# A change to a kernel

A Trainium2 kernel in raw Bass. Each change is traced through the code before it is run; then its result is given, and at the end why.

## The inputs

From the reference program:

~~~python
D_MODEL = 1024
BATCH = 1
SEQ = 1024
DEPTH = 4
DEC_BATCH = 8
DEC_SEQ = 1
PAST_LEN = 1024
PAGE_SIZE = 128
N_MIXERS = 3
N_RET = (DEPTH + 2) // 3
N_DIFF = (DEPTH + 1) // 3
N_LRU = DEPTH // 3
RET_HEADS = 4
RET_DK = 256
RET_DV = 512
RET_QK = RET_HEADS * RET_DK
RET_V = RET_HEADS * RET_DV
RET_CHUNK = 128
DIFF_HEADS = 8
DIFF_DK = 64
DIFF_DV = 2 * DIFF_DK
DIFF_QK = DIFF_HEADS * 2 * DIFF_DK
DIFF_V = DIFF_HEADS * DIFF_DV
Q_BLOCK = 128
LRU_WIDTH = 1536
LRU_BLOCKS = 12
LRU_BW = LRU_WIDTH // LRU_BLOCKS
CONV_W = 4
LRU_C = 8.0
NORM_EPS = 1e-6
kernel_name = 'hybrid_ret_diffattn_rglru_step'
~~~

The reference program's inputs, by name, type and shape:

~~~text
x_prompt: float32 [1, 1024, 1024]
x_sample: float32 [8, 1, 1024]
state_ret: float32 [2, 8, 4, 256, 512]
cache_k: float32 [1, 80, 128, 8, 128]
cache_v: float32 [1, 80, 128, 8, 128]
page_table: int32 [8, 8]
state_lru_h: float32 [1, 8, 1536]
state_lru_conv: float32 [1, 8, 3, 1536]
norm_g: float32 [4, 1024]
ret_w_in: float32 [2, 1024, 6144]
ret_w_out: float32 [2, 2048, 1024]
diff_w_in: float32 [1, 1024, 4096]
diff_q_gain: float32 [1, 64]
diff_k_gain: float32 [1, 64]
diff_lam_q1: float32 [1, 64]
diff_lam_k1: float32 [1, 64]
diff_lam_q2: float32 [1, 64]
diff_lam_k2: float32 [1, 64]
diff_sub_gain: float32 [1, 128]
diff_w_out: float32 [1, 1024, 1024]
lru_w_in: float32 [1, 1024, 3072]
lru_conv_w: float32 [1, 4, 1536]
lru_conv_b: float32 [1, 1536]
lru_wa: float32 [1, 12, 128, 128]
lru_ba: float32 [1, 1536]
lru_wx: float32 [1, 12, 128, 128]
lru_bx: float32 [1, 1536]
lru_lambda: float32 [1, 1536]
lru_w_out: float32 [1, 1536, 1024]
~~~

## The kernel

This version passes the check below. Parts that the changes do not touch are left out, as marked.

~~~python
from contextlib import ExitStack
import math
import numpy as np
import concourse.bass as bass
from concourse import mybir
P = 128
D_MODEL = 1024
SEQ = 1024
NS = 8
T = SEQ + NS
KT = D_MODEL // P
CHUNKS = [(0, 384), (384, 384), (768, 264)]
# ... lines 13 to 17 left out
RH, RDK, RDV = 4, 256, 512
# ... lines 19 to 21 left out
RET_UNITS = RH * RU_IN + RU_OUT
DH, DV = 8, 128
PAGES = 8
LAM_INIT = 0.8 - 0.6 * math.exp(-0.3 * 1)
DIFF_IN, DIFF_OUT = 32, 8
LRU_W, LRU_B = 1536, 12
LRU_IN, LRU_OUT = 24, 16
# ... lines 29 to 33 left out
AX = mybir.AxisListType
# ... lines 35 to 56 left out
        self.eng, self.sem, self.n, self.off = eng, sem, 0, 0
# ... lines 58 to 62 left out
        self.at, self.per = self.n, per
        self.off = (i - start) * per
    def done(self, rounds):
        assert self.n - self.at == self.per, (self.n - self.at, self.per)
        self.n = self.at + self.per * rounds
        self.off = 0
class Pos:
    def __init__(self, base, i=0, per=0):
        self.base, self.i, self.per = base, i, per
    def at(self, k):
        return self.base + k if self.per == 0 else self.i * self.per + (self.base + k)
    def half(self, k):
        return (self.base + k) // 2 if self.per == 0 else self.i * (self.per // 2) + (self.base + k) // 2
class Arena:
    def __init__(self, ap, size):
        self.ap, self.size, self.at = ap, size, 0
    def take(self, *shape):
        n = int(np.prod(shape))
        assert self.at + n <= self.size, f"arena: {self.at + n} of {self.size}"
        v = self.ap[:, self.at:self.at + n]
        self.at += n
        names = "abcd"[:len(shape)]
        if len(shape) > 1:
            kw = {names[i]: shape[i] for i in range(1, len(shape))}
            v = v.rearrange(f"p ({' '.join(names)}) -> p {' '.join(names)}", **kw)
        return v
UNIT_AT = [0, RET_UNITS, RET_UNITS + DIFF_IN + DIFF_OUT, RET_UNITS + DIFF_IN + DIFF_OUT + LRU_IN + LRU_OUT]
# ... lines 90 to 94 left out
def trunk(nc, A, LAYERS=4):
    ctx = ExitStack()
    with ctx:
        def sb(name, shape, dt=F32):
            return ctx.enter_context(nc.sbuf_tensor(name, shape, dt))
        def sem(name):
            return ctx.enter_context(nc.semaphore(name))
# ... lines 102 to 107 left out
        ident, ones = sb("ident", [P, P]), sb("ones", [P, P])
# ... lines 109 to 141 left out
        def hold(eng, x):
            eng.sem_inc(held[x], 1)
# ... lines 144 to 149 left out
        def split_hi(act, unit, raw, j, kt=KT):
# ... lines 151 to 153 left out
        def split_lo(pool, unit, j, kt=KT):
            pool.wait_ge(w_hi, unit.at(j) + 1)
            pool.tensor_tensor(Wl[:, j % 2, 0:kt * P], wraw[:, j % 2, 0:kt * P],
                               Wh[:, j % 2, 0:kt * P].bitcast(F32), ALU.subtract).then_inc(w_lo, 1)
            pool.wait_ge(w_lo, unit.at(j) + 1)
            pool.sem_inc(raw_free, 1)
        def unit_bank(j, c):
            return bank[(j + c) % 2]
        def unit_chunk(pe, unit, j, c, f, kt=KT, ks=None, new_h=False):
# ... lines 163 to 201 left out
        def norm_pe(pe, layer, c):
# ... lines 203 to 207 left out
            nc.tensor.matmul(NB[:, 0:w], ones[:, :], ss[:, c0:c0 + w], start=True, stop=True).then_inc(nrm_ps, 1)
# ... lines 209 to 261 left out
        def residual_dve(dve, unit, j, m, c, final, sqb, sqn):
# ... lines 263 to 266 left out
            nc.vector.tensor_tensor(x, unit_bank(j, c)[:, 0:w], x, ALU.add).then_inc(unit_ev, 1)
# ... lines 268 to 277 left out
        al = arena()
# ... lines 279 to 285 left out
        def input_sp(sp):
            sp.sem_inc(raw_free, CR)
# ... lines 288 to 338 left out
        def input_dve(dve, ch):
            nc.vector.memset(ones[:, :], 1.0).then_inc(const_ms, 1)
# ... lines 341 to 401 left out
        al = arena()
# ... lines 403 to 449 left out
        CREDITS = [(x, 1) for x in (r_tr, r_te, r_sc, r_sd, r_qd, r_o, r_st, r_su, r_sq, r_rs, r_on,
# ... lines 451 to 454 left out
        def done(n):
            return n + 2
        def ret_sp(sp, lay):
# ... lines 458 to 464 left out
            def value_rows(h, bs):
                n8, ntr = Pos(8 * RH * j_, h, 8), Pos(RTR * RH * j_, h, RTR)
                if 0 in bs:
# ... lines 468 to 470 left out
                    sp.wait_ge(r_vst, Pos(RH * j_, h, 1).at(0) * 16 + 16)
                for b in bs:
                    if b >= 4:
                        sp.wait_ge(r_sn, done(n8.at(b - 4)))
                    sp.dma_start(vbr[:, b % 4, :], v_d[b:b + 1, :].to_broadcast([P, RDV])).then_inc(r_vld[b % 4], 16)
# ... lines 476 to 629 left out
        def ret_pe(pe, lay):
            f = FILL_AT[lay]
            with pe.Fori(0, RH) as h:
                unit, raw, n1, n8, ntr = ret_places(lay, h)
                for s in range(36):
# ... lines 635 to 691 left out
                    if t == 10:
                        pe.wait_ge(r_fs, done(n1.at(0)))
                        for d in range(4):
                            last = nc.tensor.matmul(SC[:, 160:160 + NS], ones[:, :], sq_s[:, d, :], start=(d == 0),
                                                    stop=(d == 3))
                        last.then_inc(r_fin, 1)
        def ret_act(act, lay):
            j_ = lay // 3
            with act.Fori(0, RH) as h:
                unit, raw, n1, n8, ntr = ret_places(lay, h)
                n2, n4, n6 = (Pos(x * RH * j_, h, x) for x in (2, 4, 6))
                for s in range(36):
# ... lines 704 to 726 left out
                    for b in (range(4) if s == 12 else [t] if 4 <= t < NS else []):
                        act.wait_ge(r_sst[b % 4], n2.at(b // 4) * 16 + 16)
# ... lines 729 to 732 left out
                    if 0 <= t - 2 < NBLK:
                        r = t - 2
                        act.wait_ge(r_tr, done(ntr.at(18 + r)))
                        act.wait_ge(r_on_st[r % 2], n4.at(r // 2) * 16 + 16)
# ... lines 737 to 746 left out
                    if 0 <= t - 1 < NS:
                        b = t - 1
                        act.wait_ge(r_hc, n1.at(0) * 16 + 16)
                        act.wait_ge(r_sld[b % 4], n2.at(b // 4) * 16 + 16)
# ... lines 751 to 770 left out
        def ret_dve(dve, ch, lay):
            with dve.Fori(0, RH) as h:
                unit, raw, n1, n8, ntr = ret_places(lay, h)
                n2 = Pos(2 * RH * (lay // 3), h, 2)
                ch.loop(h, 0, RCH)
                for s in range(36):
# ... lines 777 to 793 left out
                    if 0 <= t - 1 < NBLK:
# ... lines 795 to 800 left out
                        else:
                            dve.wait_ge(r_su, prior(n8.at(r)))
                            nc.vector.scalar_tensor_tensor(St[:, 0, :], St[:, 0, :], gamC, SB0[:, :], ALU.mult, ALU.add)
                            nc.vector.scalar_tensor_tensor(St[:, 1, :], St[:, 1, :], gamC, SB1[:, :], ALU.mult,
                                                           ALU.add).then_inc(r_su, 1)
# ... lines 806 to 808 left out
                    if 0 <= t < NBLK:
# ... lines 810 to 813 left out
                        nc.vector.tensor_tensor(qdT[:, t % 2, :, :], qT[:, :, t * P:(t + 1) * P],
                                                qdec.rearrange("p (x n) -> p x n", x=1).to_broadcast([P, 2, P]),
                                                ALU.mult).then_inc(r_qd, 1)
                    if 0 <= t - 1 < NS:
                        b = t - 1
                        dve.wait_ge(r_vld[b % 4], n2.at(b // 4) * 16 + 16)
                        dve.wait_ge(r_sg, done(n8.at(b)))
                        for x in range(2):
                            last = nc.vector.scalar_tensor_tensor(sring[:, b % 4, x, :], vbr[:, b % 4, :],
                                                                  kT[:, x, SEQ + b:SEQ + b + 1], sring[:, b % 4, x, :],
                                                                  ALU.mult, ALU.add)
# ... lines 825 to 830 left out
                    if t == 11:
                        dve.wait_ge(r_fin, done(n1.at(0)))
                        rsqrt(dve, ch, SC[:, 160:160 + NS], 1.0 / RDV, rs_s[:, :], nt)
                        nc.vector.tensor_tensor(so[:, :, :], so[:, :, :],
                                                rs_s[:, :].rearrange("p (x n) -> p x n", x=1).to_broadcast([P, 4, NS]),
                                                ALU.mult).then_inc(r_fo, 1)
            ch.done(RH)
        def ret_pool(pool, lay):
            with pool.Fori(0, RH) as h:
                unit = Pos(UNIT_AT[lay], h, RU_IN)
                for j in range(RU_IN):
                    split_lo(pool, unit, j + 1)
        PG = PAGES * P
        TX = SEQ + P
        al = arena()
# ... lines 846 to 851 left out
        kring, vring = al.take(2, PG), al.take(2, PG)
        prod = al.take(TX)
        dgst = al.take(2, WMAX)
# ... lines 855 to 860 stand in the diff
        lamv = sc2[:, 0, 0, 0:256].rearrange("p (a d) -> p a d", a=4)
        lam2, negl = al.take(2), al.take(1)
        ptab = al.take(NS * PAGES)
        ppk = al.take(3 * NS)
        assert A["cache_k"].shape[1] <= 128 and PAGES <= 9
        rsk, rsn, ktmp = al.take(18), al.take(18), al.take(2, 18)
        stok, sbt = al.take(2, PAGES, NS), al.take(PAGES)
        pTs = al.take(9 * NS)
# ... lines 869 to 876 left out
        DTR, DOB = bank[4], bank[5]
# ... lines 878 to 880 left out
        d_tr, d_te = sem("d_tr"), sem("d_te")
        d_kn = sem("d_kn")
        d_qs = sem("d_qs")
        d_t3, d_ns, d_nr, d_nn, d_ng = (sem(x) for x in ("d_t3", "d_ns", "d_nr", "d_nn", "d_ng"))
        d_qst, d_qb = sem("d_qst"), sem("d_qb")
# ... lines 886 to 891 stand in the diff
        d_o, d_sq, d_rs, d_on = sem("d_o"), sem("d_sq"), sem("d_rs"), sem("d_on")
        d_th = sem("d_th")
        d_gst, d_ost = sems("d_gst", 2), sems("d_ost", 2)
# ... lines 895 to 901 stand in the diff
        SLABS = {5: [0], 6: [1, 2], 7: [3, 4], 8: [5], 9: [6, 7]}
# ... lines 903 to 909 stand in the diff
            for s in range(12):
                if attn:
                    out += [("V", x) for x in V_AT.get(s, [])]
                if attn and 1 <= s <= 8:
                    out += [("B", s - 1, x) for x in range((s - 1) // 4 + 1)]
                if proj:
# ... lines 916 to 922 stand in the diff
        class Round:
            def __init__(self, i, proj, attn, dyn):
                uses = diff_uses(proj, attn)
                self.i, self.proj, self.attn = i, proj, attn
                def pos(base, per):
                    return Pos(base, i, per) if dyn else Pos(base + per * i)
                self.unit = pos(UNIT_AT[1], 4)
                self.n1, self.n2, self.n3, self.n4, self.n8 = (pos(0, x) for x in (1, 2, 3, 4, 8))
                self.p1, self.p4, self.p8, self.p16 = (pos(-x, x) for x in (1, 4, 8, 16))
                self.base = Pos(DN0 - DN, i, DN) if dyn else Pos(0 if i == 0 else DN0 + (i - 1) * DN)
                self.tr = lambda *use: self.base.at(uses.index(use))
        def diff_rounds(eng, body, ch=None):
            body(Round(0, True, False, False))
            with eng.Fori(1, DH) as i:
                if ch is not None:
                    ch.loop(i, 1, DCH_PER)
                body(Round(i, True, True, True))
            if ch is not None:
                ch.done(DH - 1)
            body(Round(DH, False, True, False))
        def diff_sp(sp):
            win, wout = A["diff_w_in"][0], A["diff_w_out"][0]
            def weights(h, j):
                load_w(sp, Pos(RAW_AT[1], h, 4), j, w_block(win, 0, KT, h * P + COLS[j] * D_MODEL))
            def slab(cache, ring, ld, used, n8, h, b):
                sp.wait_ge(used, n8.at(b) + 1)
                hold(sp, "sp")
                for p in range(PAGES):
# ... lines 951 to 957 left out
            def query_rows(r):
                sp.wait_ge(d_qs, done(r.n2.at(0)))
                sp.dma_start(q_d, qtk[0:NS, SEQ:TX]).then_inc(d_qst, 16)
                sp.wait_ge(d_qst, r.n1.at(0) * 16 + 16)
                sp.dma_start(qb[:, :, :].rearrange("p b d -> p (b d)"),
                             q_d.rearrange("(a b) d -> a (b d)", a=1).to_broadcast([P, NS * P])).then_inc(d_qb, 16)
            def body(r, last_proj=False):
                i = r.i
                for what, x in (("V", 0), ("V", 1), ("K", 0), ("K", 1), ("W", 2), ("V", 2), ("W", 3), ("V", 3), ("V", 4), ("V", 5), ("V", 6), ("N", 0), ("V", 7), ("Q", 0), ("K", 2), ("K", 3), ("K", 4), ("K", 5), ("K", 6), ("N", 1), ("K", 7)):
                    if what == "V" and r.attn:
                        slab(A["cache_v"], vring, d_vld, d_vu, r.p8, i - 1, x)
                    if what == "K" and r.proj:
                        slab(A["cache_k"], kring, d_kld, d_ku, r.n8, i, x)
                    if what == "Q" and r.proj:
                        query_rows(r)
                    if what == "W" and r.proj:
                        weights(i, x)
                    if what == "N" and r.proj and not last_proj:
                        weights(i + 1, x)
                    if what == "N" and last_proj:
                        load_w(sp, Pos(RAW_AT[1] + 32), x, w_block(wout, 0, KT, x * P))
# ... lines 979 to 986 left out
            sp.dma_start(gqb, A["diff_q_gain"].to_broadcast([P, 64])).then_inc(d_ld, 16)
            sp.dma_start(gkb, A["diff_k_gain"].to_broadcast([P, 64])).then_inc(d_ld, 16)
            for x, name in enumerate(("diff_lam_q1", "diff_lam_k1", "diff_lam_q2", "diff_lam_k2")):
                sp.dma_start(lamv[:, x, :], A[name].to_broadcast([P, 64])).then_inc(d_ld, 16)
# ... lines 991 to 993 left out
            body(Round(0, True, False, False))
            with sp.Fori(1, DH - 1) as i:
                body(Round(i, True, True, True))
            body(Round(DH - 1, True, True, False), True)
            body(Round(DH, False, True, False))
            out_sp(sp, 1, wout, UNIT_AT[1] + 32, RAW_AT[1] + 32, [(4, 0)], diff_stage_wait, loaded=2,
                   after=lru_setup_sp if LAYERS > 2 else None)
        def diff_stage_wait(sp, lay):
            for x in range(2):
                sp.wait_ge(d_gst[x], 16 * DH * (2 - x) + 16)
                sp.wait_ge(d_ost[x], 16 * 4 * DH + 16)
            for x in (d_kst, d_vst, d_sst):
                sp.wait_ge(x, 16 * DH + 16)
            sp.wait_ge(d_rows, 32 * DH + 16)
            sp.wait_ge(d_sfo, done(DH - 1))
            sp.wait_ge(d_te, done(DN0 + (DH - 1) * DN + len(diff_uses(False, True)) - 1))
        def diff_pe(pe):
            def body(r):
                def bank_free(*use):
                    pe.wait_ge(d_te, prior(r.tr(*use)))
                def scores(t):
                    pe.wait_ge(d_mx, prior(r.p16.at(2 * t)))
                    W = (t + 1) * P
                    for a in range(0, W, 512):
                        e = min(W, a + 512)
                        for m in range(2):
                            last = nc.tensor.matmul(SSC[m][:, a:e], qf[64 * m:64 * m + 64, t * P:(t + 1) * P],
                                                    kf[64 * m:64 * m + 64, a:e], start=True, stop=True)
                            if e == W:
                                last.then_inc(d_sc, 1)
                def probs(tb, half):
                    bank_free("B", tb, half)
                    for y in range(min(4, tb + 1 - 4 * half)):
                        b = 4 * half + y
                        last = nc.tensor.transpose(DTR[:, y * P:(y + 1) * P], sc2[:, tb % 2, 0, b * P:(b + 1) * P],
                                                   ident[:, :])
                    last.then_inc(d_tr, 1)
                for s in range(12):
                    if r.attn and s < NBLK:
                        if s == 0:
# ... lines 1034 to 1046 stand in the diff
                        pe.wait_ge(d_pc, done(r.p8.at(s - 1)))
                        probs(s - 1, 0)
                    if r.attn and NBLK // 2 < s <= NBLK:
                        probs(s - 1, 1)
                    if r.proj:
                        unit_chunk(pe, r.unit, s // NC_, s % NC_, FILL_AT[1], ks=range(KT // 2, KT))
                        for x in T1_AT.get(s, []):
# ... lines 1054 to 1057 left out
                            for b, w in blocks_of(cs):
                                o = b * P - c0
                                last = nc.tensor.transpose(DTR[0:w, o:o + P], hraw[:, x % 2, o:o + w], ident[:, :])
                            last.then_inc(d_tr, 1)
                        if s in T2_AT:
                            x = T2_AT[s]
                            pe.wait_ge(d_kn, done(r.n2.at(x)))
                            if r.attn:
# ... lines 1066 to 1070 left out
                    if r.attn and 1 <= s <= NBLK:
                        tb = s - 1
                        pe.wait_ge(d_te, done(r.tr("B", tb, tb // 4)))
                        pe.wait_ge(d_on, prior(r.p8.at(tb)))
                        for b in range(tb + 1):
                            last = nc.tensor.matmul(DOB[:, 0:P], pT[:, tb % 2, b, :], vf[:, b, :], start=(b == 0),
                                                    stop=(b == tb))
                        last.then_inc(d_o, 1)
                    if r.attn and 2 <= s <= 9:
# ... lines 1080 to 1086 stand in the diff
                    if r.proj and s == 9:
                        pe.wait_ge(d_t2e, done(r.n2.at(1)))
                        pe.wait_ge(d_sb, done(r.n1.at(0)))
                        hold(pe, "pe")
                        for m in range(2):
                            for p in range(PAGES):
# ... lines 1093 to 1095 left out
                if r.proj:
# ... lines 1097 to 1099 left out
                    for p in range(PAGES):
                        nc.tensor.transpose(DTR[:, p * NS:(p + 1) * NS], es[0:NS, 0, p * P:(p + 1) * P],
                                            ident[0:NS, 0:NS])
                    nc.tensor.matmul(DTR[:, 64:72], ones[0:NS, :], diagw[0:NS, :], start=True, stop=True)\
                      .then_inc(d_tr, 1)
            diff_rounds(pe, body)
            out_pe(pe, 1, UNIT_AT[1] + 32, [(4, 0)], LAST == 1)
        def diff_act(act):
# ... lines 1108 to 1111 left out
            def t1_copy(r, x):
# ... lines 1113 to 1116 left out
                act.wait_ge(d_tr, done(r.tr("T1", x)))
                if x == K0:
                    act.wait_ge(d_kst, r.n1.at(0) * 16 + 16)
                    act.wait_ge(d_rows, r.n2.at(0) * 16 + 16)
                if x == V0:
                    act.wait_ge(d_vst, r.n1.at(0) * 16 + 16)
                if cs == 2:
                    rows = {0: qtk[0:NS, SEQ:TX], 1: ktk[0:NS, SEQ:TX], 3: vs8[0:NS, :]}[js]
                    act.activation(rows, DTR[0:NS, 256:384], ACT.Copy)
                if x == 11:
                    act.activation(vsf, hraw[:, 1, 256:264], ACT.Copy)
                act.activation(dst[:, c0:c0 + nb * P], DTR[:, 0:nb * P], ACT.Copy).then_inc(d_te, 1)
                if x in (2, 5):
                    act.wait_ge(d_te, done(r.tr("T1", x)))
                    act.sem_inc(d_t3, 1)
            def body(r):
# ... lines 1133 to 1138 left out
                for s in range(12):
                    j, c = divmod(s, NC_)
                    c0, w = CHUNKS[c]
                    for x in V_AT.get(s, []) if r.attn else []:
                        act.wait_ge(d_tr, done(r.tr("V", x)))
# ... lines 1144 to 1150 stand in the diff
                            act.wait_ge(d_tr, done(r.tr("B", tb, half)))
                            nb = min(4, tb + 1 - 4 * half)
                            act.activation(pT[:, tb % 2, 4 * half:4 * half + nb, :].rearrange("p b t -> p (b t)"),
                                           DTR[:, 0:nb * P], ACT.Copy).then_inc(d_te, 1)
                    if r.attn and 2 <= s <= 9:
                        act.wait_ge(d_rs, done(r.p8.at(s - 2)))
                        if s > 2:
                            act.wait_ge(d_tr, done(r.tr("D", s - 3)))
                        act.activation(donb, DOB[:, 0:P], ACT.Copy, scale=drs).then_inc(d_on, 1)
                    if r.attn and s < NBLK:
                        W = (s + 1) * P
                        act.wait_ge(d_nm, done(r.p8.at(s)))
                        for m in range(2):
                            act.activation(sc2[:, s % 2, m, 0:W], sc2[:, s % 2, m, 0:W], ACT.Exp,
                                           bias=nm2[:, s % 2, m:m + 1], accum_out=l2[:, s % 2, m:m + 1]).then_inc(d_ex, 1)
                    if r.proj:
# ... lines 1167 to 1170 left out
                        if j != 2:
                            if s == 9:
                                act.wait_ge(unit_ev, ev_val(r.unit.at(2), 2))
                            if s < 2:
                                act.wait_ge(d_tr, r.base.at(0) + 1)
                            else:
                                act.wait_ge(d_tr, done(r.tr("T1", {9: 5, 10: 5}.get(s, s - 2))))
                            act.activation(hraw[:, s % 2, 0:w], src, ACT.Copy).then_inc(unit_ev, 1)
                        else:
                            act.wait_ge(d_gst[c % 2], (r.n1.at(0) if c == 1 else r.n2.at(c // 2)) * 16 + 16)
                            act.activation(dgst[:, c % 2, 0:w], src, ACT.Tanh, scale=0.5).then_inc(d_th, 1)
                        for x in T1_AT.get(s, []):
# ... lines 1183 to 1186 left out
                        if s in T2_AT:
                            x = T2_AT[s]
                            act.wait_ge(d_t2, done(r.n2.at(x)))
                            act.activation((qf, kf)[x], SSC[x], ACT.Copy).then_inc(d_t2e, 1)
                        if s == 9:
                            act.wait_ge(d_kn, done(r.n2.at(1)))
# ... lines 1193 to 1197 left out
                    if r.attn and 1 <= s <= NBLK:
                        act.wait_ge(d_o, done(r.p8.at(s - 1)))
                        act.activation(junk, DOB[:, 0:P], ACT.Square, accum_out=dsq).then_inc(d_sq, 1)
                    if r.attn and 2 <= s <= 9:
                        tb = s - 2
                        act.wait_ge(d_tr, done(r.tr("D", tb)))
                        act.wait_ge(d_ost[tb % 2], r.p4.at(tb // 2) * 16 + 16)
                        act.activation(donst[:, tb % 2, :], DTR[:, 0:P], ACT.Copy, scale=sgf).then_inc(d_te, 1)
                        act.wait_ge(d_te, done(r.tr("D", tb)))
                        act.dma_start(on_d[bass.ds(i - 1, 1), :, tb * P:(tb + 1) * P].rearrange("a p t -> (a p) t"),
                                      donst[:, tb % 2, :]).then_inc(d_ost[tb % 2], 16)
                    if r.proj and s == 10:
                        act.wait_ge(d_snm, done(r.n1.at(0)))
                        for m in range(2):
                            act.activation(es[0:NS, m, :], SSC[m][0:NS, :], ACT.Exp, bias=snm[0:NS, m:m + 1],
                                           accum_out=sl[0:NS, m:m + 1])
                        for m in range(2):
# ... lines 1215 to 1221 stand in the diff
                if r.proj:
                    t1_copy(r, 11)
                    act.wait_ge(d_te, done(r.tr("T1", 11)))
# ... lines 1225 to 1228 left out
            diff_rounds(act, body)
            out_act(act, 1, UNIT_AT[1] + 32, RAW_AT[1] + 32, [(4, 0)], LAST == 1)
        DCH_PER = 183
        def diff_dve(dve, ch):
# ... lines 1233 to 1235 left out
            ch.link(nc.vector.tensor_copy(pk, ids[:, :, 0:PAGES:3]))
            for y in (1, 2):
                n = (PAGES - y + 2) // 3
                last = nc.vector.scalar_tensor_tensor(pk[:, :, 0:n], ids[:, :, y:PAGES:3], float(128 ** y), pk[:, :, 0:n],
                                                      ALU.mult, ALU.add)
# ... lines 1241 to 1246 left out
            nc.vector.tensor_reduce(lam2, prod[:, 0:P].rearrange("p (a d) -> p a d", a=2), AX.X, ALU.add)\
# ... lines 1248 to 1253 left out
            ch.link(nc.vector.scalar_tensor_tensor(negl, lam2[:, 1:2], -LAM_INIT, lam2[:, 0:1], ALU.add, ALU.subtract))
            dve.sem_inc(d_set, 1)
            def max_scores(r, t, m):
                W = (t + 1) * P
                dve.wait_ge(d_sc, done(r.p16.at(2 * t + m)))
                if m == 0 and t >= 2:
                    dve.wait_ge(d_tr, done(r.tr("B", t - 2, (t - 2) // 4)))
                hold(dve, "dve")
                nc.vector.tensor_tensor_reduce(
                    out=sc2[:, t % 2, m, 0:W], in0=SSC[m][:, 0:W], in1=strip[:, SEQ - W:SEQ], scale=1.0,
                    scalar=-1e30, op0=ALU.add, op1=ALU.max, accum_out=mx2[:, t % 2, m:m + 1]).then_inc(d_mx, 1)
            def combine(r, tb):
                W = (tb + 1) * P
# ... lines 1267 to 1271 left out
                nc.vector.scalar_tensor_tensor(sc2[:, tb % 2, 0, 0:W], sc2[:, tb % 2, 1, 0:W], ratio,
                                               sc2[:, tb % 2, 0, 0:W], ALU.mult, ALU.add).then_inc(d_pc, 1)
            def norm(r, x):
                dve.wait_ge(d_ns, done(r.n2.at(x)))
                nc.vector.tensor_reduce(rsk[:, 0:16], nsq[0].rearrange("p (g d) -> p g d", d=64), AX.X, ALU.add)
                nc.vector.tensor_reduce(rsk[:, 16:18], nsq[1].rearrange("p (g d) -> p g d", d=64), AX.X, ALU.add)\
                  .then_inc(d_nr, 1)
                dve.wait_ge(d_nr, done(r.n2.at(x)))
                dve.wait_ge(d_kn, prior(r.n2.at(x)))
                rsqrt(dve, ch, rsk, 1.0 / 64, rsn, ktmp, d_nn)
            def body(r):
                if r.attn:
                    ch.link(nc.vector.tensor_scalar(strip, strip, 0.5, None, ALU.mult))
                if r.proj:
                    ch.link(nc.vector.tensor_scalar(sbt, sbt, 0.5, None, ALU.mult))
                for s in range(12):
                    if r.attn and s < NBLK:
                        max_scores(r, s, 0)
                    if r.attn and 1 <= s <= EARLY:
                        combine(r, s - 1)
                    if r.attn and 2 <= s <= 9:
                        tb = s - 2
                        dve.wait_ge(d_sq, done(r.p8.at(tb)))
                        d0 = rl0[:, tb % 2:tb % 2 + 1]
                        ch.link(nc.vector.scalar_tensor_tensor(dx, dsq, d0, d0, ALU.mult, ALU.mult))
                        dve.wait_ge(d_on, prior(r.p8.at(tb)))
                        rsqrt(dve, ch, dx, 1.0 / DV, drs, rnt)
                        nc.vector.tensor_tensor(drs, drs, d0, ALU.mult).then_inc(d_rs, 1)
                    if r.attn and s < NBLK:
                        max_scores(r, s, 1)
# ... lines 1302 to 1308 stand in the diff
                        nc.vector.tensor_tensor(osq2, osm, osm, ALU.mult).then_inc(d_ssq, 1)
                    if r.proj:
                        if 6 <= s <= 8:
                            c = s - 6
                            w = CHUNKS[c][1]
                            dve.wait_ge(d_th, done(r.n3.at(c)))
                            dve.wait_ge(unit_ev, ev_val(r.unit.at(2), c) - 1)
                            nc.vector.scalar_tensor_tensor(dgst[:, c % 2, 0:w], dgst[:, c % 2, 0:w], 1.0,
                                                           unit_bank(2, c)[:, 0:w], ALU.add, ALU.mult)\
# ... lines 1318 to 1323 stand in the diff
                            ch.link(nc.vector.tensor_tensor(prod[0:NS, 0:P], qtk[0:NS, SEQ:TX], ktk[0:NS, SEQ:TX],
                                                            ALU.mult))
                            ch.link(nc.vector.tensor_reduce(sself[0:NS, :],
                                                            prod[0:NS, 0:P].rearrange("p (g d) -> p g d", d=64),
                                                            AX.X, ALU.add))
                        for b in SLABS.get(s, []):
                            if b == 0:
                                dve.wait_ge(d_qb, r.n1.at(0) * 16 + 16)
                            dve.wait_ge(d_kld[b % 2], (r.n4.at(b // 2) * PAGES) * 16 + 16 * PAGES)
                            ch.link(nc.vector.tensor_tensor(
                                prod[:, 0:PG].rearrange("p (g d) -> p g d", g=PAGES),
                                kring[:, b % 2, :].rearrange("p (g d) -> p g d", g=PAGES),
                                qb[:, b, :].rearrange("p (a d) -> p a d", a=1)
                                .to_broadcast([P, PAGES, P]), ALU.mult))
                            nc.vector.tensor_reduce(stok[:, :, :, b].rearrange("p m g -> p g m"),
                                                    prod[:, 0:PG].rearrange("p (g m d) -> p g m d", g=PAGES, m=2),
                                                    AX.X, ALU.add).then_inc(d_ku, 1)
                            dve.wait_ge(d_ku, r.n8.at(b) + 3)
                        if s in NORM_AT:
                            norm(r, NORM_AT.index(s))
                        if s == 9:
                            for m in range(2):
                                last = nc.vector.tensor_tensor(stok[:, m, :, :], stok[:, m, :, :],
                                                               sbt.rearrange("p (g a) -> p g a", a=1)
                                                               .to_broadcast([P, PAGES, NS]), ALU.add)
                            last.then_inc(d_sb, 1)
                    if r.proj and s == 10:
                        dve.wait_ge(d_st, done(r.n1.at(0)))
                        nc.vector.tensor_reduce(smx[0:NS, 0:1], SSC[0][0:NS, :], AX.X, ALU.max)
                        ch.link(nc.vector.tensor_reduce(smx[0:NS, 1:2], SSC[1][0:NS, :], AX.X, ALU.max))
# ... lines 1354 to 1356 left out
                        ch.link(nc.vector.tensor_tensor(sl[0:NS, :], sl[0:NS, :], sef[0:NS, :], ALU.add))
# ... lines 1358 to 1360 left out
                        ch.link(nc.vector.tensor_scalar(wself[0:NS, :], sef[0:NS, 1:2], sl[0:NS, 1:2], None, ALU.mult))
                        ch.link(nc.vector.scalar_tensor_tensor(wself[0:NS, :], sef[0:NS, 0:1], sl[0:NS, 0:1],
                                                               wself[0:NS, :], ALU.mult, ALU.add))
# ... lines 1364 to 1370 stand in the diff
                        rsqrt(dve, ch, fsum, 1.0 / DV, ors, ont)
                        nc.vector.scalar_tensor_tensor(osm, osm, sgf, ors, ALU.mult, ALU.mult).then_inc(d_sfo, 1)
                if r.proj:
                    dve.wait_ge(d_tr, done(r.tr("P")))
                    nc.vector.tensor_copy(pTs, DTR[:, 0:72]).then_inc(d_te, 1)
                    dve.wait_ge(d_te, done(r.tr("P")))
# ... lines 1377 to 1387 stand in the diff
                        pool.wait_ge(d_nr, prior(n2.at(j)))
                        pool.tensor_tensor(nsq[1], v[:, SEQ:TX], v[:, SEQ:TX], ALU.mult)
                        pool.tensor_tensor(nsq[0], v[:, 0:SEQ], v[:, 0:SEQ], ALU.mult).then_inc(d_ns, 1)
                        pool.wait_ge(d_nn, done(n2.at(j)))
                        for x, (ga_, ge) in enumerate(((16, 18), (0, 16))):
                            part = g3[:, ga_:ge, :]
                            pool.tensor_tensor(part, part, rsn[:, ga_:ge].rearrange("p (g a) -> p g a", a=1)
                                               .to_broadcast([P, ge - ga_, 64]), ALU.mult).then_inc(d_ng, 1)
# ... lines 1396 to 1401 stand in the diff
        OH, OC, OHS, OCS = 0, 1, 4, 12
        al = arena()
        xpad = al.take(3 + SEQ)
        xcv, gtr, gti, ga, gm, hb, lg, pb = (al.take(T) for _ in range(8))
        al.at = LRU_STAGE + 2 * KT * WMAX
# ... lines 1407 to 1423 left out
        CREDITS += [(x, 1) for x in (l_xc, l_tg, l_at, l_m, l_sq, l_h, l_th, l_pr)] + [(l_gt, 12)]
        CREDITS += [(x, 16) for x in (l_hst,)]
        LU, LF = UNIT_AT[2], FILL_AT[2]
        def lru_at(n):
            return (Pos(LU, n, 2), Pos(0, n, 1), Pos(0, n, 2), Pos(0, n, 3), Pos(0, n, 6))
# ... lines 1429 to 1435 left out
        def lru_setup_sp(sp):
            rows = 0
            for name in ("state_lru_conv", "state_lru_h", "lru_conv_w", "lru_conv_b", "lru_ba", "lru_bx", "lru_lambda"):
                src = {"state_lru_conv": lambda a: a[0].rearrange("b r w -> (b r) w"),
                       "state_lru_h": lambda a: a[0], "lru_conv_w": lambda a: a[0]}.get(name, lambda a: a)(A[name])
# ... lines 1441 to 1444 left out
        def lru_sp(sp):
            win, wout = A["lru_w_in"][0], A["lru_w_out"][0]
            def weights(n):
                for j in range(2):
                    load_w(sp, Pos(LU, n, 2), j, w_block(win, 0, KT, n * P + j * LRU_W))
# ... lines 1450 to 1457 left out
            with sp.Fori(0, LRU_B // 2 - 1) as i:
# ... lines 1459 to 1468 left out
        def lru_pe(pe):
# ... lines 1470 to 1474 left out
            def block(n, slot, pair):
                unit, n1, n2, n3, n6 = lru_at(n)
# ... lines 1477 to 1488 left out
            with pe.Fori(0, LRU_B // 2) as i:
# ... lines 1490 to 1498 left out
        def lru_act(act):
            act.wait_ge(l_z, 1)
            act.activation(sp_[1], sp_[1], ACT.Exp).then_inc(l_z, 1)
            def block(n):
                unit, n1, n2, n3, n6 = lru_at(n)
# ... lines 1504 to 1534 left out
            with act.Fori(0, LRU_B) as n:
# ... lines 1536 to 1551 left out
        def lru_dve(dve, ch):
# ... lines 1553 to 1560 left out
            ch.link(nc.vector.tensor_scalar(s, z, 2.0, None, ALU.add))
# ... lines 1562 to 1565 left out
            for k in range(17, 2, -2):
                ch.link(nc.vector.scalar_tensor_tensor(p, p, 1.0 / k, q, ALU.add, ALU.mult))
            ch.link(nc.vector.scalar_tensor_tensor(p, p, 1.0, s, ALU.add, ALU.mult))
            ch.link(nc.vector.tensor_scalar(neg, neg, 0.0, 0.5, ALU.max, ALU.mult))
            ch.link(nc.vector.tensor_tensor(p, p, neg, ALU.add))
# ... lines 1571 to 1573 left out
            dve.sem_inc(l_set, 1)
            def block(n):
                unit, n1, n2, n3, n6 = lru_at(n)
# ... lines 1577 to 1584 left out
                for k in range(4):
                    tap = lp[:, LW + k:LW + k + 1]
                    src_s = cs[:, :, k] if k < 3 else xs8
                    if k == 0:
                        nc.vector.tensor_scalar(xcv[:, SEQ:T], src_s, tap, lp[:, LB:LB + 1], ALU.mult, ALU.add)
                        ins = nc.vector.tensor_scalar(xcv[:, 0:SEQ], xpad[:, 0:SEQ], tap, lp[:, LB:LB + 1], ALU.mult,
                                                      ALU.add)
                    else:
                        nc.vector.scalar_tensor_tensor(xcv[:, SEQ:T], src_s, tap, xcv[:, SEQ:T], ALU.mult, ALU.add)
                        ins = nc.vector.scalar_tensor_tensor(xcv[:, 0:SEQ], xpad[:, k:k + SEQ], tap, xcv[:, 0:SEQ],
                                                             ALU.mult, ALU.add)
# ... lines 1596 to 1598 left out
                def g_mul(c):
# ... lines 1600 to 1602 left out
                    nc.vector.scalar_tensor_tensor(lg[:, c0:c0 + w], lg[:, c0:c0 + w], 1.0,
                                                   unit_bank(1, c)[:, 0:w], ALU.add, ALU.mult).then_inc(unit_ev, 1)
# ... lines 1605 to 1608 left out
                nc.vector.scalar_tensor_tensor(gm, gm, 1.0, gtr, ALU.add, ALU.mult).then_inc(l_m, 1)
# ... lines 1610 to 1626 left out
            dve.sem_inc(l_oev, 1)
# ... lines 1628 to 1642 left out
        def _(sp):
            for x, n in CREDITS:
                sp.sem_inc(x, n)
            sp.sem_inc(unit_ps, CR_PS)
            sp.sem_inc(unit_ev, CR)
# ... lines 1648 to 1723 left out
~~~

## The check

Each version is built for the chip and then run in the instruction-level simulator with its race detector on. The run must end, and the outputs must be finite and agree with the reference within bounds. A version can fail by a data race, a semaphore race, a deadlock, NaN or inf, wrong values, a read of memory that it has not written, or a refusal by the build. The simulator fills memory that was never written with NaN and refuses most reads of bytes that still belong to an earlier tile. The race detector takes semaphore waits and drains, with what follows from them, as order. Queue order serves between TensorE's matmuls and transposes, except in the row-tile case below; on another engine it does not order a compute instruction's write after an earlier compute instruction's read, whatever the distance. It also counts as data races, when nothing orders them, two engines on one PSUM bank and 32-partition quadrant, reads included; two matmuls from different row tiles of one tiling mode into one bank and quadrant; and two Pool instructions in which different Q7 cores both read or both write the same 16 partitions, the cores being counted from each operand's start partition. A wait on an engine's compute instruction covers its earlier compute instructions. Most reads of SBUF or PSUM bytes last written under another tensor's name are refused, padding included.

## Change 1, to the kernel above

~~~diff
--- before.py
+++ after.py
@@ -855,6 +855,7 @@
         donst = al.take(2, P)
         donb, junk = al.take(P), al.take(P)
         vs8 = al.take(P)
+        vsum = al.take(2, P)
         qb = al.take(NS, P)
         gqb, gkb = al.take(64), al.take(64)
         sgf = al.take(1)
@@ -886,6 +887,7 @@
         d_t2, d_t2e = sem("d_t2"), sem("d_t2e")
         d_kld, d_vld = sems("d_kld", 2), sems("d_vld", 2)
         d_ku, d_vu = sem("d_ku"), sem("d_vu")
+        d_vw = sem("d_vw")
         d_sb, d_st, d_snm, d_sex, d_spc = sem("d_sb"), sem("d_st"), sem("d_snm"), sem("d_sex"), sem("d_spc")
         d_ssq, d_sfo = sem("d_ssq"), sem("d_sfo")
         d_sc, d_mx, d_nm, d_ex, d_pc = sem("d_sc"), sem("d_mx"), sem("d_nm"), sem("d_ex"), sem("d_pc")
@@ -895,7 +897,7 @@
         d_kst, d_vst, d_sst, d_rows = sem("d_kst"), sem("d_vst"), sem("d_sst"), sem("d_rows")
         CREDITS += [(x, 1) for x in (d_qs, d_t3, d_ns, d_nr, d_nn, d_ng, d_tr, d_te, d_kn, d_t2, d_t2e, d_sb, d_st, d_snm, d_sex, d_spc, d_ssq, d_sfo,
                                      d_sc, d_mx, d_nm, d_ex, d_pc, d_o, d_sq, d_rs, d_on, d_th)]
-        CREDITS += [(x, 2) for x in (d_ku, d_vu)]
+        CREDITS += [(x, 2) for x in (d_ku, d_vu)] + [(d_vw, 1)]
         CREDITS += [(x, 16) for x in (*d_gst, *d_ost, d_kst, d_vst, d_sst, d_rows)]
         Q0, K0, G0, V0 = 0, 3, 6, 9
         COLS = (0, 1, 3, 2)
@@ -903,7 +905,9 @@
         T1_AT = {1: [0], 2: [1], 3: [2], 4: [3], 5: [4], 6: [5], 10: [9], 11: [10, 11]}
         EARLY = 5
         NORM_AT = (4, 7)
-        V_AT = {0: [0], 1: [1], 2: [2], 3: [3], 4: [4], 5: [5], 6: [6], 7: [7]}
+        V_AT = {3: [0, 1], 5: [2, 3], 7: [4, 5], 9: [6, 7]}
+        VSUM_AT = {2: [0, 1], 4: [2, 3], 6: [4, 5], 8: [6, 7]}
+        VW_AT = ((0, 1, 2), (3, 4, 5), (6, 7))
         T2_AT = {8: 0, 9: 1}
         def diff_uses(proj, attn):
             out = []
@@ -916,7 +920,7 @@
                     out += [("T1", x) for x in T1_AT.get(s, [])]
                 if attn and 2 <= s <= 9:
                     out.append(("D", s - 2))
-                if attn and s == 9:
+                if attn and s == 10:
                     out.append(("F",))
             return out + [("P",)] * proj
         DN0, DN = len(diff_uses(True, False)), len(diff_uses(True, True))
@@ -1034,13 +1038,10 @@
                             pe.wait_ge(d_te, r.base.at(0) + 1)
                         scores(s)
                     for x in V_AT.get(s, []) if r.attn else []:
-                        pe.wait_ge(d_vld[x % 2], (r.p4.at(x // 2) * PAGES) * 16 + 16 * PAGES)
+                        pe.wait_ge(d_vu, r.p8.at(x) + 3)
                         bank_free("V", x)
-                        for p in range(PAGES):
-                            last = nc.tensor.matmul(DTR[:, 0:1], vring[:, x % 2, p * P:(p + 1) * P],
-                                                    pTs[:, p * NS + x:p * NS + x + 1], start=(p == 0),
-                                                    stop=(p == PAGES - 1))
-                        last.then_inc(d_tr, 1)
+                        nc.tensor.matmul(DTR[:, 0:1], vsum[:, x % 2, :], ones[:, 0:1], start=True, stop=True)\
+                          .then_inc(d_tr, 1)
                     if r.proj:
                         unit_chunk(pe, r.unit, s // NC_, s % NC_, FILL_AT[1], ks=range(0, KT // 2))
                     if r.attn and 1 <= s <= NBLK:
@@ -1080,7 +1081,7 @@
                         pe.wait_ge(d_on, done(r.p8.at(s - 2)))
                         bank_free("D", s - 2)
                         nc.tensor.transpose(DTR[:, 0:P], donb, ident[:, :]).then_inc(d_tr, 1)
-                    if r.attn and s == 9:
+                    if r.attn and s == 10:
                         pe.wait_ge(d_ssq, done(r.p1.at(0)))
                         bank_free("F")
                         nc.tensor.matmul(DTR[:, 0:NS], ones[:, :], osq2, start=True, stop=True).then_inc(d_tr, 1)
@@ -1144,7 +1145,6 @@
                         if x == 0:
                             act.wait_ge(d_sst, r.p1.at(0) * 16 + 16)
                         act.activation(osm[:, x:x + 1], DTR[:, 0:1], ACT.Copy).then_inc(d_te, 1)
-                        act.sem_inc(d_vu, 1)
                     if r.attn and 1 <= s <= NBLK:
                         tb = s - 1
                         for half in range(tb // 4 + 1):
@@ -1215,7 +1215,7 @@
                             last = act.activation(sef[0:NS, m:m + 1], sself[0:NS, m:m + 1], ACT.Exp,
                                                   bias=snm[0:NS, m:m + 1])
                         last.then_inc(d_sex, 1)
-                    if r.attn and s == 10:
+                    if r.attn and s == 11:
                         act.wait_ge(d_sfo, done(r.p1.at(0)))
                         act.dma_start(on_d[bass.ds(i - 1, 1), :, SEQ:T].rearrange("a p t -> (a p) t"), osm)\
                            .then_inc(d_sst, 16)
@@ -1302,7 +1302,7 @@
                         dve.wait_ge(d_mx, done(r.p16.at(2 * s + 1)))
                         nc.vector.tensor_scalar(nm2[:, s % 2, :], mx2[:, s % 2, :], -1.0, None, ALU.mult)\
                           .then_inc(d_nm, 1)
-                    if r.attn and s == 8:
+                    if r.attn and s == 9:
                         dve.wait_ge(d_te, done(r.tr("V", 7)))
                         ch.link(nc.vector.tensor_tensor(vsf, vsf, pTs[:, 64:72], ALU.mult))
                         ch.link(nc.vector.tensor_tensor(osm, osm, vsf, ALU.add))
@@ -1318,6 +1318,11 @@
                               .then_inc(unit_ev, 1)
                     if r.attn and EARLY <= s < NBLK:
                         combine(r, s)
+                    for x in VSUM_AT.get(s, []) if r.attn else []:
+                        dve.wait_ge(d_vw, done(r.p8.at(x)))
+                        dve.wait_ge(d_tr, done(r.tr("V", x - 2)) if x >= 2 else r.base.at(0) + 1)
+                        nc.vector.tensor_reduce(vsum[:, x % 2, :], vring[:, x % 2, :].rearrange("p (g d) -> p d g", d=P),
+                                                AX.X, ALU.add).then_inc(d_vu, 1)
                     if r.proj:
                         if s == 8:
                             dve.wait_ge(d_kn, done(r.n2.at(1)))
@@ -1364,7 +1369,7 @@
                         nc.vector.tensor_scalar(diagw[0:NS, :], ident[0:NS, 0:NS], wself[0:NS, :], None, ALU.mult)
                         nc.vector.scalar_tensor_tensor(es[0:NS, 0, :], es[0:NS, 0, :], sl[0:NS, 0:1], es[0:NS, 1, :],
                                                        ALU.mult, ALU.add).then_inc(d_spc, 1)
-                    if r.attn and s == 9:
+                    if r.attn and s == 10:
                         dve.wait_ge(d_tr, done(r.tr("F")))
                         nc.vector.tensor_copy(fsum, DTR[:, 0:NS]).then_inc(d_te, 1)
                         dve.wait_ge(d_te, done(r.tr("F")))
@@ -1377,11 +1382,20 @@
             diff_rounds(dve, body, ch)
             out_dve(dve, ch, 1, UNIT_AT[1] + 32, [(4, 0)], LAST == 1, 0.5)
         def diff_pool(pool):
-            with pool.Fori(0, DH) as h:
-                unit, n2, n4 = Pos(UNIT_AT[1], h, 4), Pos(0, h, 2), Pos(0, h, 4)
+            def weigh(r, x):
+                pool.wait_ge(d_te, r.base.at(0) + 1)
+                pool.wait_ge(d_vld[x % 2], (r.p4.at(x // 2) * PAGES) * 16 + 16 * PAGES)
+                v3 = vring[:, x % 2, :].rearrange("p (g d) -> p g d", d=P)
+                pool.tensor_tensor(v3, v3, pTs[:, x:x + (PAGES - 1) * NS + 1:NS].rearrange("p (g a) -> p g a", a=1)
+                                   .to_broadcast([P, PAGES, P]), ALU.mult).then_inc(d_vw, 1)
+            def body(r):
+                unit, n2, n4 = r.unit, r.n2, r.n4
                 for j in range(4):
-                    split_lo(pool, unit, j + 1)
-                    if j in (0, 1):
+                    if r.proj:
+                        split_lo(pool, unit, j + 1)
+                    for x in VW_AT[j] if r.attn and j < 3 else ():
+                        weigh(r, x)
+                    if r.proj and j in (0, 1):
                         v, gain = ((qtk, gqb), (ktk, gkb))[j]
                         g3 = v.rearrange("p (g d) -> p g d", d=64)
                         pool.wait_ge(d_t3, done(n2.at(j)))
@@ -1396,6 +1410,7 @@
                             pool.wait_ge(d_ng, done(n4.at(2 * j + x)))
                             pool.tensor_tensor(part, part, gain.rearrange("p (a d) -> p a d", a=1)
                                                .to_broadcast([P, ge - ga_, 64]), ALU.mult).then_inc((d_qs, d_kn)[x], 1)
+            diff_rounds(pool, body)
             out_pool(pool, 1, UNIT_AT[1] + 32, [(4, 0)], LAST == 1)
         LC0, LH0, LW, LB, LBA, LBX, LY, LNY = 0, 24, 32, 36, 37, 38, 39, 40
         NPAR, NOUT = 40, 36
~~~

### Trace

1. The hunks in order.
- Arena: `vsum = al.take(2, P)`, 256 floats per partition.
- Semaphores: new `d_vw`, credit 1. `d_vu` keeps credit 2.
- `V_AT` becomes {3:[0,1], 5:[2,3], 7:[4,5], 9:[6,7]}. New are `VSUM_AT` {2:[0,1], 4:[2,3], 6:[4,5], 8:[6,7]} and `VW_AT` ((0,1,2),(3,4,5),(6,7)).
- `diff_uses`: "F" moves from s 9 to s 10.
- PE: the V step becomes one matmul of `vsum[:, x % 2, :]` with `ones[:, 0:1]` into `DTR[:, 0:1]` (bank 4), after a wait on `d_vu`. "F" moves to s 10.
- ACT: `act.sem_inc(d_vu, 1)` is removed; the `osm` store moves from s 10 to s 11.
- DVE: the `vsf`/`osm` block moves from s 8 to s 9 and the "F" block to s 10. A new reduce goes from `vring` into `vsum` and increments `d_vu`.
- Pool: `weigh` multiplies `vring` in place by `pTs` columns. The Fori becomes `diff_rounds(pool, body)`.

2. Arena and operands. The arena's size stands in a left-out line and the growth is 1 KiB per partition, so no sum is formed. For `pTs[:, x:x + (PAGES - 1) * NS + 1:NS]` with x = 7, the slice 7:64:8 gives 7, 15, ..., 63, which is eight elements inside 72. The view `v3` is [128, 8, 128] in SBUF, legal on Pool. The reduce reads `p (g d) -> p d g` as [128, 128, 8], and over X gives 128 values. The matmul has K = 128, M = 128, N = 1. It sums over partitions what the DVE summed over pages, so the arithmetic equals the old product with `pTs`. `ones` is written by an early memset. This closes.

3. Who orders the `vring` bytes? Slab x lands with `d_vld[x % 2]`; for round 1, x = 0 the Pool waits for 128. Pool writes in place and raises `d_vw`. DVE waits `done(r.p8.at(x))` = x + 2, which is the credit plus x + 1 increments. DVE reduces and raises `d_vu`. SP waits `used, n8.at(b) + 1` before slab b. With credit 2 that needs b - 1 increments, so slab b - 2 has been reduced. PE waits x + 3, which needs x + 1 increments. The chain covers both slots and keeps the `d_vld` wait ordered ahead of the next increments on that semaphore.

4. Who orders `pTs`? Pool waits `d_te` at `r.base.at(0) + 1`, the credit plus every earlier use, of which the last is "P", the DVE copy into `pTs`. The next overwrite of `pTs` is at the end of the DVE body, after the waits for `d_vw` of x = 6, 7 at s 8. `vsum` slot x % 2 is rewritten only after `d_tr` of V x - 2, or at x < 2 after `r.base.at(0) + 1` on `d_tr`, which covers the previous round's matmuls. These close.

5. Does the new Pool order agree with the new DVE order? Round 1 has `proj` and `attn` both true. Pool at j = 0 runs `split_lo(pool, unit, 1)`, then `weigh` for 0, 1, 2, then the norm block for j = 0. That block waits `d_t3`, squares, raises `d_ns`, then runs `pool.wait_ge(d_nn, done(n2.at(j)))`. Only after it come j = 1, `split_lo` and `weigh` for 3, 4, 5.
DVE at s = 2 takes x = 0 and 1, whose `d_vw` values 2 and 3 arrive. At s = 3 there is no vsum. At s = 4 `VSUM_AT` gives [2, 3]. For x = 2 the wait is for 4, met by the third `weigh`. For x = 3 the wait is `done(3)` = 5. Pool has raised `d_vw` three times, so it stands at 1 + 3 = 4.

6. Can Pool get to `weigh(r, 3)`? It needs the `d_nn` increment of this round's norm 0. On the DVE that is `rsqrt(dve, ch, rsk, 1.0 / 64, rsn, ktmp, d_nn)` inside `norm(r, x)`, called by `if s in NORM_AT: norm(r, NORM_AT.index(s))`. `NORM_AT` is (4, 7), so norm 0 runs at s = 4. The diff puts the `VSUM_AT` loop ahead of that `if r.proj:` block in the same s. The DVE queue is in order, so norm 0 stands behind the wait for `d_vw` 5. `rsqrt` itself is left out. Pool's wait scales with `n2`, two per round, and round 0 supplies only its own two norms, so no earlier increment serves round 1. Pool waits for DVE norm 0, and DVE waits for Pool `weigh` 3: a cycle on every schedule.

7. Does another source of `d_vw` break the cycle? The printed credit is `[(d_vw, 1)]` and the only increment is in `weigh`. None does. The old code had no such dependence of DVE on Pool, since PE read `vring` directly.

8. The SP order, as a second place. Its list ends `("V", 6), ("N", 0), ("V", 7), ("Q", 0)`. Slab V 7 needs `d_vu` at 8, credit 2 plus six increments, so vsum 0 to 5. Vsum 4 and 5 come at DVE s = 6. But DVE at s = 5 has `SLABS[5] = [0]` with `dve.wait_ge(d_qb, r.n1.at(0) * 16 + 16)`, and `d_qb` is raised only by `query_rows`, which SP issues after V 7. In round 1 that asks for 32 while round 0 gave 16. DVE at s = 5 would wait for SP, and SP for DVE at s = 6: a second cycle, independent of the first. Before the change ACT raised `d_vu` for x = 4 at s 4 and for x = 5 at s 5 from PE work, ahead of the DVE's need.

9. Round 0 has `attn` false: no `weigh`, no vsum, no V slab, and it runs as before. Round 1 is thus the first place where either cycle can be met. At s = 2 the DVE needs slabs 0 and 1 only, which the two `d_vu` credits allow, so s = 4 is reachable.

10. The moved blocks. The `osm` block at s 9 waits "V" 7, and PE issues V 7 at the start of s 9. "F" at s 10 follows `d_ssq` raised at DVE s 9. `diff_uses` lists "F" at s 10 as well, so the indices agree. The store at s 11 follows `d_sfo` at DVE s 10. The count of `ch.link` calls per round is unchanged, since the new reduce and product are not linked, so `DCH_PER` keeps its value.

11. Weighing. The buffer orderings close, and no race or wrong value appears ahead of the stop. The cycle at DVE s = 4 of round 1 (`d_vw` against `d_nn`) is certain and is met first. The one at s = 5 (`d_qb` against `d_vu`) stands behind it. The forecast is that the run stops with Pool, DVE and then all others waiting.

Verdict before the run: it deadlocks (chance of passing: 2 in 100).

### Result

The version deadlocked.

~~~text
DeadlockException: Deadlock detected!
simulate(): machine quiescent with 7 timeline(s) still parked — deadlock:
  Core 0: DVE waits for PL, PL waits for DVE.
  The program has branches, so an instruction said to be still to come may never run.
  Core 0: DVE is stuck at I-19523 (RegisterAlu, just before kernel.py:1324): d_vw (Sem191) is 4 and must be >= 5. PL I-22816 (TensorTensor, kernel.py:1389) adds 1 on each pass of its loop, and PL is stuck in that loop at I-22842; 15 more instructions would add to it.
  Core 0: PL is stuck at I-22842 (TensorTensor, kernel.py:1408): d_nn (Sem179) is 3 and must be >= 4. DVE I-19581 (TensorScalarPtr, kernel.py:443) would add 1, but comes 28 instructions after I-19523, where DVE is stuck; 1 more instruction would add to it.
  Core 0: ACT is stuck at I-15897 (Activation, kernel.py:1147): d_tr (Sem172) is 25 and must be >= 26. PE I-8637 (Matmult, kernel.py:1032) adds 1 on each pass of its loop, and PE is stuck in that loop at I-8878; 67 more instructions would add to it.
  Core 0: PE is stuck at I-8878 (RegisterAlu, just before kernel.py:1043): d_vu (Sem190) is 5 and must be >= 6. DVE I-19336 (TensorReduce, kernel.py:1324) adds 1 on each pass of its loop, and DVE is stuck in that loop at I-19523; 15 more instructions would add to it.
  Core 0: SP is stuck at I-1728 (EventSemaphore, just before kernel.py:956): d_vu (Sem190) is 5 and must be >= 6. DVE I-19336 (TensorReduce, kernel.py:1324) adds 1 on each pass of its loop, and DVE is stuck in that loop at I-19523; 15 more instructions would add to it.
~~~

## Trying a fix

Steps 5 and 6 found this: DVE wants `d_vw` 5 from `weigh` 3, Pool wants `d_nn` 4 from norm 0. Step 8 found the cycle hidden behind it, over `d_qb` and `d_vu`. `weigh` 3 belongs before Pool's norm 0, and the query rows before slab V 6.

~~~diff
--- before.py
+++ after.py
@@ -908,5 +908,5 @@
         V_AT = {3: [0, 1], 5: [2, 3], 7: [4, 5], 9: [6, 7]}
         VSUM_AT = {2: [0, 1], 4: [2, 3], 6: [4, 5], 8: [6, 7]}
-        VW_AT = ((0, 1, 2), (3, 4, 5), (6, 7))
+        VW_AT = ((0, 1, 2, 3), (4, 5), (6, 7))
         T2_AT = {8: 0, 9: 1}
         def diff_uses(proj, attn):
@@ -968,5 +968,5 @@
             def body(r, last_proj=False):
                 i = r.i
-                for what, x in (("V", 0), ("V", 1), ("K", 0), ("K", 1), ("W", 2), ("V", 2), ("W", 3), ("V", 3), ("V", 4), ("V", 5), ("V", 6), ("N", 0), ("V", 7), ("Q", 0), ("K", 2), ("K", 3), ("K", 4), ("K", 5), ("K", 6), ("N", 1), ("K", 7)):
+                for what, x in (("V", 0), ("V", 1), ("K", 0), ("K", 1), ("W", 2), ("V", 2), ("W", 3), ("V", 3), ("V", 4), ("V", 5), ("Q", 0), ("V", 6), ("N", 0), ("V", 7), ("K", 2), ("K", 3), ("K", 4), ("K", 5), ("K", 6), ("N", 1), ("K", 7)):
                     if what == "V" and r.attn:
                         slab(A["cache_v"], vring, d_vld, d_vu, r.p8, i - 1, x)
~~~

`weigh` 3 needs slab 3, freed by the reduce of slab 1 at DVE s = 2. V 5 needs the reduce of slab 3 at s = 4, so `Q` is reached before s = 5; V 6 and V 7 follow the reduces at s = 6. K 1 still guards `qb`. No count or space changes. The left-out places of `split_hi`, on which `weigh` 4 and 6 now depend, are the main risk. Chance of passing: 77 in 100.

The patched version passed the check.

The run confirms that both edits together let the check end clean; the patched version was not run on a chip. The patch cures the fault and keeps the whole change. The move of `("Q", 0)` was not tested alone, so its need rests on the recount. Given up is some freedom of order: Pool's norm 0 now stands behind slab 3, and the loads of V 6 and V 7 behind the query rows. The printed lines show no other place to mend.

## Why change 1 failed

The rule, from the code, is that each queue meets its waits in order, so an increment issued behind a wait cannot serve anything that the wait depends on. Before the change PE read `vring` directly, so no DVE wait needed a V product that Pool queues behind norm 0. A chip would hang too: the Trainium skill's page "Debugging Trainium Hangs" names unsatisfiable semaphore waits as a cause.

The trace in hindsight. The forecast was right, and steps 5 and 6 decided it. Step 6 left the body of `rsqrt` open; the message settles it, since a DVE instruction 28 after the stuck one would add the missing `d_nn`.

Step 8's second cycle was not reached by the failing run, where SP stood at V 5, but it holds on recount. It closes one slab earlier than the step puts it: V 6 already needs five reduces, and the fifth, of slab 4, is at DVE s = 6. The patched version lacks this cycle, since `("Q", 0)` follows `("V", 5)`, whose four reduces are done at s = 4. Step 8 is also wrong that the SP list ends with `("Q", 0)`: the entries from `("K", 2)` to `("K", 7)`, with `("N", 1)` among them, follow it. The cycle does not turn on them.

To carry over. When work is moved onto an engine that already exchanges waits with another, list both queues' waits in issue order for the first full round and check that each increment precedes any wait that depends on it. Check the load order in the same way when a slot's release moves to a later consumer.
